# A change to a kernel

A Trainium2 kernel in raw Bass. Each change is traced through the code before it is run; then its result is given, and at the end why.

## The inputs

From the reference program:

~~~python
D_MODEL = 1024
BATCH = 1
SEQ = 256
DEPTH = 1
CHUNK = 64
Q_BLOCK = 128
NORM_EPS = 1e-6
MLA_HEADS = 8
MLA_Q_RANK = 384
MLA_KV_RANK = 256
MLA_NOPE = 64
MLA_ROPE = 32
MLA_QK_DIM = MLA_NOPE + MLA_ROPE
MLA_V = 64
ROPE_THETA = 10000.0
FOX_HEADS = 8
FOX_HEAD_DIM = 64
FOX_WIDTH = FOX_HEADS * FOX_HEAD_DIM
SSM_HEADS = 16
SSM_HEAD_DIM = 64
SSM_INNER = SSM_HEADS * SSM_HEAD_DIM
SSM_GROUPS = 2
SSM_STATE = 128
SSM_CONV = 4
SSM_XBC = SSM_INNER + 2 * SSM_GROUPS * SSM_STATE
D_FF = 2816
FFN_CONV = 3
N_BRANCH = 3
MLA_OUT = MLA_HEADS * MLA_V
MLA_IN = MLA_Q_RANK + MLA_KV_RANK + MLA_ROPE
FOX_IN = 3 * FOX_WIDTH + FOX_HEADS
SSM_IN = SSM_INNER + SSM_XBC + SSM_HEADS
GATE_IN = N_BRANCH * D_MODEL
D_IN = MLA_IN + FOX_IN + SSM_IN + GATE_IN
DEPTH_2 = 2
HEAD_DIM = 64
N_SB_HEADS = 12
SB_WIDTH = N_SB_HEADS * HEAD_DIM
N_MEM_HEADS = 4
MEM_WIDTH = N_MEM_HEADS * HEAD_DIM
MEM_TOKENS = 256
MIX_WIDTH = SB_WIDTH + MEM_WIDTH
POOL_WINDOWS = (2, 4, 8, 16)
SB_BLOCK = 128
def setup_inputs(seed=0):
    out = dict(first_inputs(seed))
    for name, value in second_inputs(seed + 1).items():
        if name != "x":
            out[name + "_2"] = value
    return out
def setup_inputs(seed=0):
    import zlib
    import numpy as np
    out = dict(_drawn_inputs(seed))
    spreads = {}
    factors = {'norm_mix_g': 3.321,
     'b_gate': 8.0,
     'mla_q_norm_g': 8.0,
     'mla_kv_norm_g': 8.0,
     'mla_q_gain': 8.0,
     'mla_k_gain': 8.0,
     'fox_q_gain': 8.0,
     'fox_k_gain': 8.0,
     'ssm_conv_b': 7.439,
     'ssm_D': 45.055,
     'ssm_norm_g': 5.024,
     'norm_ffn_g': 3.937,
     'ffn_conv_b': 8.0,
     'mem_norm_2': 8.0,
     'a_norm_mix_2': 3.907,
     'a_scale_2': 3.93,
     'a_w_mem_kv_2': 2.728,
     'a_norm_ffn_2': 3.438,
     'kv_norm_2': 14.472,
     'b_norm_mix_2': 8.0,
     'b_w_mem_kv_2': 2.925,
     'b_norm_ffn_2': 10.427}
    for name, (base, spread) in spreads.items():
        noise = np.random.default_rng([zlib.crc32(name.encode()), seed]).standard_normal(out[name].shape)
        drawn = base * np.exp(spread * noise) if base else spread * noise
        out[name] = __import__('jax').numpy.asarray(drawn.astype(out[name].dtype))
    for name, factor in factors.items():
        out[name] = (out[name] * factor).astype(out[name].dtype)
    return out
~~~

## The kernel

This version passes the check below. Parts that the changes do not touch are left out, as marked.

~~~python
from collections import Counter
from contextlib import ExitStack
import numpy as np
import concourse.bass as bass
from concourse import mybir
ALU = mybir.AluOpType
ACT = mybir.ActivationFunctionType
AX_X = mybir.AxisListType.X
F32 = mybir.dt.float32
I32 = mybir.dt.int32
F32R = mybir.dt.float32r
P = 128
S = 256
TT = S // P
DM = 1024
KC = DM // P
# ... lines 17 to 23 left out
SSM_XBC = 1536
N_XBC = SSM_XBC // P
SSM_H = 16
# ... lines 27 to 48 left out
def constants():
    at, parts = {}, []
# ... lines 51 to 53 left out
    zero = 0 * one
# ... lines 55 to 87 left out
    first = np.concatenate(parts, 1)
# ... lines 89 to 96 left out
def parameters(i):
    at, parts = {}, []
# ... lines 99 to 114 left out
    both = np.concatenate([cw, cb], 0)
# ... lines 116 to 119 left out
    put("A_log", np.broadcast_to(np.tile(i["ssm_A_log"][0], 2), (P, 2 * SSM_H)))
# ... lines 121 to 167 left out
def load_key(stage, i):
    if stage in ("uk", "uv"):
# ... lines 170 to 172 left out
    if stage == "uq":
        return "uq", i // 2
# ... lines 175 to 182 stand in the diff
    def late(name, groups):
        per = len(groups) // 4
        out = []
        for i in range(4):
            out += groups[per * i:per * i + per] + [("sq", name, i)]
            if i:
                out.insert(len(out) - 1 - (per > 1), ("ns", name, i - 1))
# ... lines 190 to 207 stand in the diff
        n = len(heads)
        out = [("G", *heads[0])]
# ... lines 210 to 215 stand in the diff
            out += [("G", *heads[t + 1])] if t + 1 < n else []
            out += fill(t)
        return out
    dense = [("g", "xbc", n) for n in range(6)] + [("g", "z", n) for n in range(4)]
    dense += [(("g", "gate", 4 + n), ("g", "brf", n))[m] for n in range(4) for m in (0, 1)]
    dense += [(("g", "gate", n), ("g", "brm", n))[m] for n in range(4) for m in (0, 1)]
# ... lines 222 to 249 left out
    heads = [("sb", h) for h in range(12)] + [("memb", h) for h in range(4)]
# ... lines 251 to 254 left out
STEPS = order()
# ... lines 256 to 261 left out
    group, load, last, s_use, t_use, o_use, normed, split = {}, {}, {}, {}, {}, {}, {}, {}
# ... lines 263 to 299 left out
SMALL = [s[1] for s in STEPS if s[0] == "nm" and s[1][1:].isdigit() and s[1] != "x1"]
SOFTMAX = ("fox", "mla", "mema", "memb")
GROUP, LOAD, LAST, S_USE, T_USE, O_USE, NORMED, SPLITS = number(STEPS)
# ... lines 303 to 319 left out
        before = BY_LOAD.get(LOAD[key] - RING)
        if before is not None and before not in SPLITS:
# ... lines 322 to 339 left out
def build(nc, cst_at, par_at, x_in, mem_in, pos_in, cst_in, cst2_in, par_in, w, out):
    with ExitStack() as ctx:
        def sb(name, shape, dt=F32):
            return ctx.enter_context(nc.sbuf_tensor(name, shape, dt))
        def sem(name):
            return ctx.enter_context(nc.semaphore(name))
        ring = sb("ring", [P, RING, SLOT])
        w_hi = sb("w_hi", [P, 2, SLOT], F32R)
        w_lo = sb("w_lo", [P, 2, SLOT], F32R)
        cst = sb("cst", [P, cst_in.shape[1]])
        par = sb("par", [P, par_in.shape[1]])
# ... lines 351 to 357 stand in the diff
        mvv = sb("mvv", [P, 2, TT, S])
        fdt = sb("fdt", [P, 4, 48])
        logf = sb("logf", [P, TT, FOX_H])
        adt = sb("adt", [P, TT, SSM_H])
        rT = sb("rT", [P, TT])
        expA = sb("expA", [P, 2 * SSM_H])
        halves = sb("halves", [P, 24 + 5 * N_XBC])
# ... lines 365 to 368 left out
        st = sb("st", [P, 2, 8])
        acc = sb("acc", [P, 2, 2 * S])
        sg = sb("sg", [P, 2, 2 * S])
        def zone():
            z = ExitStack()
            return z, lambda name, shape, dt=F32: z.enter_context(nc.sbuf_tensor(name, shape, dt))
        z, zb = zone()
        merged = zb("merged", [P, KC, S])
        vals = zb("vals", [P, 2, TT, FOX_W])
        fv = vals[:, 0, :, :]
        mv = vals[:, 1, :, :]
        fqk = zb("fqk", [P, 8, S])
        mqk = zb("mqk", [P, 16, S])
# ... lines 382 to 389 stand in the diff
        cqkv = xbc[:, 0:5, :]
        zs = mem
# ... lines 392 to 394 left out
        yssm = mqk[:, 0:8, :]
        gates3 = mqk[:, 8:16, :]
        z.close()
        z, zb = zone()
# ... lines 399 to 404 stand in the diff
        merged_h = zb("merged_h", [P, KC, S], F32R)
        merged_l = zb("merged_l", [P, KC, S], F32R)
        z.close()
        z, zb = zone()
# ... lines 409 to 411 left out
        z, zb = zone()
# ... lines 413 to 421 left out
        z, zb = zone()
# ... lines 423 to 427 left out
        banks = [ctx.enter_context(nc.psum_tensor(f"bank{b}", [P, 512], F32)) for b in range(RING)]
        Sb = [ctx.enter_context(nc.psum_tensor(f"S{b}", [P, 512], F32)) for b in range(2)]
        Tb = ctx.enter_context(nc.psum_tensor("T", [P, 512], F32))
        Ob = ctx.enter_context(nc.psum_tensor("O", [P, 512], F32))
        const_in = sem("const_in")
        x_here = [sem(f"x_here{i}") for i in range(4)]
# ... lines 434 to 437 left out
        s_done, t_done, o_done = sem("s_done"), sem("t_done"), sem("o_done")
# ... lines 439 to 447 left out
        small_ready = sem("small_ready")
        half_ready = sem("half_ready")
# ... lines 450 to 452 left out
        headed = sem("headed")
# ... lines 454 to 462 left out
        rest_in = sem("rest_in")
        head_hi = sem("head_hi")
# ... lines 465 to 470 stand in the diff
        stored = sem("stored")
        padded = sem("padded")
        def C(name, a=0, b=None):
            o, n = cst_at[name]
            which = cst
            if o >= cst.shape[1]:
                which, o = cst2, o - cst.shape[1]
            return which[:, o + a:o + (n if b is None else b)]
# ... lines 479 to 481 left out
        def Pm(name, c=0, p0=0, p1=P):
            o = par_at[name] + c
            return par[p0:p1, o:o + 1]
# ... lines 485 to 487 left out
        def flat(ap):
            return ap.rearrange("p a b -> p (a b)")
# ... lines 490 to 508 left out
        def head_io(k, h):
            hp = 64 * (h % 2)
            c = h // 2
            vs = slice(64 * h, 64 * h + 64)
            if k == "fox":
                return fqk[hp:hp + 64, c, :], fqk[hp:hp + 64, 4 + c, :], fv[:, :, vs], yf[:, c, :]
            if k == "mla":
                return mqk[0:QK, h, :], mqk[0:QK, 8 + h, :], mv[:, :, vs], ym[:, c, :]
            if k == "sb":
                return qk_sb[hp:hp + 64, c, :], qk_sb[hp:hp + 64, 6 + c, :], v_sb[:, :, vs], mix_sb[:, c, :]
            if k == "ssd":
                return None, None, xtok[:, :, vs], yssm[:, c, :]
            layer = 0 if k == "mema" else 1
            to = mixa[:, 6 + c, :] if k == "mema" else mix_sb[:, 6 + c, :]
            return (qma_ if k == "mema" else qm)[hp:hp + 64, c, :], mk[hp:hp + 64, layer, c, :], mvv[:, layer, :, vs], to
        def split_to(name):
            if name == "mixb":
                return [("kv_norm_2", xn2h, xn2l), ("b_norm_mix_2", xh, xl)]
            if name == "x1":
                return [("norm_mix_g", xrh, xrl)]
            return [(norm_io(name)[2], xh, xl)]
        def used(key):
            return (half_done, HALVES[key] + 1) if key in HALVES else (grouped, LAST[key] + 1)
        def sums_bank(name):
            return Tb if name == "ssm" else Sb[S_USE["nm", name] % 2]
        def stick_parts(h):
            both = (sc, G)[h % 2]
            return both[:, 0, 0:384], both[:, 1, 0:384]
        def halves_of(wide):
            return (0, wide // 2), (wide // 2, wide)
        def hid_parts(j):
            return (t[:, bass.ds(j, 1), :].rearrange("p o t -> p (o t)") for t in (hid_hi, hid_lo))
        block = ctx.enter_context(nc.Block())
# ... lines 542 to 551 stand in the diff
            done = {("min", 0)}
            def load(key):
                n = LOAD[key]
                src = w["ukv" if key[0] == "ukv" else key[0]][key[1]]
                if n >= RING:
                    before = BY_LOAD[n - RING]
                    sp.wait_ge(*((lo_ready, SPLITS[before] + 1) if before in SPLITS else used(before)))
                sp.dma_start(ring[:, n % RING, 0:src.shape[-1]], src).then_inc(landed[n % RING], 16)
            def ffn_loads(name):
# ... lines 561 to 564 left out
                with sp.Fori(1, NFF // RING) as it:
                    for u in range(RING):
                        sp.wait_ge(lo_ready, it * RING + (q0 + u - RING + 1))
                        sp.dma_start(ring[:, (n0 + u) % RING, :],
                                     src[bass.ds(it * RING + u, 1), :, :].rearrange("o p n -> (o p) n"))\
                          .then_inc(landed[(n0 + u) % RING], 16)
                for j in range(NFF // RING * RING, NFF):
# ... lines 572 to 577 stand in the diff
                    sp.dma_start(flat(mem[:, :, :]), mem_in).then_inc(mem_here, 16)
                elif s[0] == "g":
                    key = load_key(*s[1:])
# ... lines 581 to 584 left out
                elif s[0] == "ffn":
                    ffn_loads(s[1])
                    if s[1] == "1":
                        sp.wait_ge(normed, NORMED["ffn1"] + 4)
                        sp.dma_start(cst2[:, :], cst2_in).then_inc(cst2_here, 16)
            for i in range(4):
                sp.wait_ge(normed, NORMED["last"] + i + 1)
                sp.dma_start(out[:, 2 * i * S:2 * (i + 1) * S], flat(x[:, 2 * i:2 * i + 2, :])).then_inc(stored, 16)
            sp.wait_ge(stored, 64)
        @block.tensor
        def _(pe):
# ... lines 596 to 617 left out
            def three(out, w_of, x_of, ks, wait=None, stationary=True, whole=True, start=True, **kw):
# ... lines 619 to 628 left out
            def staggered(outs, w_of, x_of, first):
                for ks in (range(0, KC - 2), range(KC - 2, KC)):
                    for m, out in enumerate(outs):
# ... lines 632 to 638 stand in the diff
                if first is not None and len(parts) == 2:
                    return staggered([b[0:width, m * S:m * S + S] for m, (_, width) in enumerate(parts)],
                                     lambda m, a, k: W[a][:, k * wide + parts[m][0]:k * wide + sum(parts[m])],
                                     lambda a, k: xs[a][:, k, :], first)
                for m, (c0, width) in enumerate(parts):
                    if half not in (None, m):
# ... lines 645 to 651 stand in the diff
                W = split_parts(load_key(stage, i))
                b = banks[GROUP[stage, i] % RING]
                for tt in range(TT):
                    if half not in (None, tt):
# ... lines 656 to 660 left out
            def feature_major(stage, i, W, kc, wide, parts, src, first=None, kp=P):
                b = banks[GROUP[stage, i] % RING]
                for m, (c0, width, p0) in enumerate(parts):
                    for k in range(kc):
                        if first is not None and m == 0:
                            pe.wait_ge(*first(k))
                        last = mm(b[p0:p0 + width, m * S:m * S + S], W[0:kp, k * wide + c0:k * wide + c0 + width],
                                  src(k), start=(k == 0), stop=(k == kc - 1))
                return last
# ... lines 670 to 683 left out
            two = [(0, P, 0), (P, P, 0)]
            two3 = [(0, P), (P, P)]
            def ahead(i, m, k0):
# ... lines 687 to 690 left out
                if m == 0 and k0 < 6:
                    pe.wait_ge(headed, O_USE["sb", 5 if k0 else 3] + 1)
# ... lines 693 to 712 left out
            def group(stage, i, half=None):
# ... lines 714 to 716 left out
                if ("half", stage, i) in STEPS and half is None:
                    half = 1
# ... lines 719 to 722 left out
                W = ring[:, u % RING, :]
                raw = (xrh, xrl)
                if (stage, i) == ("min", 0):
                    for quarter in range(4):
                        pe.wait_ge(*((lo_ready, 1) if quarter == 3 else (head_low, quarter + 1)))
                        for m in range(2):
                            last = three(banks[g % RING][:, m * S:m * S + S],
                                         lambda a, k: (w_hi, w_lo)[a][:, 0, k * 256 + m * P:k * 256 + (m + 1) * P],
# ... lines 731 to 739 stand in the diff
                    last = feature3(stage, i, P + QK, [(0, P), (P, QK)], None, raw)
                elif stage == "fv":
                    last = token3(stage, i, 256)
                elif stage[:4] == "down":
                    base = FFN_BASE[stage[4]]
                    hidden = lambda k: (up_hid, base + k + 1)
                    for half in range(2):
                        parts = split_parts((stage, 2 * i + half))
# ... lines 748 to 768 left out
                elif stage == "memkv":
                    ms = lambda k: mem[:, k, :]
                    if i % 2 == 0:
                        last = feature_major(stage, i, W, KC, 256, two, ms, after("mem") if i == 0 else None)
# ... lines 773 to 782 stand in the diff
                    last = feature3(stage, i, 256, two3, (lambda k: (merged_lo, k // 2 + 1)) if i == 0 else None,
                                    (merged_h, merged_l))
                elif stage == "qma":
                    last = feature3(stage, i, 256, two3, after("mixa"))
# ... lines 787 to 795 left out
                elif stage == "outa":
                    if i == 0:
                        have("wg", 2)
                        pe.wait_ge(headed, O_USE["mema", 1] + 1)
# ... lines 800 to 806 left out
                elif stage in ("qq", "qmb"):
                    pe.wait_ge(normed, NORMED["mixb"] + KC)
                    last = feature3(stage, i, 256, two3, half=half)
                elif stage == "outb":
                    if i == 0:
                        pe.wait_ge(headed, O_USE["memb", 1] + 1)
# ... lines 813 to 819 left out
            def ffn(name):
                g0, q0 = GROUP["up" + name, 0], SPLITS["up" + name, 0]
                def up(u, it):
# ... lines 823 to 825 left out
                    W = w_hi[:, q % 2, :], w_lo[:, q % 2, :]
                    w_of = lambda m, a, k: W[a][:, k * 256 + m * P:k * 256 + (m + 1) * P]
                    x_of = lambda a, k: (xh, xl)[a][:, k, :]
                    halves = [banks[g % RING][:, m * S:(m + 1) * S] for m in range(2)]
                    if isinstance(it, int) and u == it == 0:
                        staggered(halves, w_of, x_of, after("ffn" + name)).then_inc(grouped, 1)
# ... lines 832 to 863 left out
            def norm_sums(s):
# ... lines 865 to 871 left out
                if name in SMALL:
                    lhs = C("blk") if width == 64 else Cp("ones", 0, QK, 0, QK)
                    half = SMALL.index(name) % 2
# ... lines 875 to 878 left out
            def scores(s):
# ... lines 880 to 891 left out
                if k == "fox":
                    if h == 0:
                        pe.wait_ge(normed, NORMED["f3"] + 1)
# ... lines 895 to 922 left out
            def turn(s):
# ... lines 924 to 940 left out
                blocks = [0, 1, 2] if k in ("fox", "mla") else [0, 2, 1, 3]
                for j, c in enumerate(blocks):
                    last = nc.tensor.transpose(b[:, j * P:(j + 1) * P], pr[:, r, c * P:(c + 1) * P], C("ident"))
                last.then_inc(t_done, 1)
            def values(s):
                _, k, h = s
                _, _, v, _ = head_io(k, h)
                if h % 2 == 0 and O_USE[k, h // 2] >= 1:
                    pe.wait_ge(headed, O_USE[k, h // 2])
                if k in SOFTMAX:
                    pe.wait_ge(t_free, T_USE["C", k, h] + 1)
                else:
                    n["weighted"] += 1
                    pe.wait_ge(weighted, n["weighted"])
                if k == "fox" and h == 0:
# ... lines 956 to 960 left out
                if k == "sb" and h % 4 == 0:
                    have("kv", h // 4)
                if k == "ssd" and h == 0:
                    pe.wait_ge(t_free, T_USE["xt", 3] + 1)
                p = pT[:, h % 2, :]
                hp = 64 * (h % 2)
                o = Ob[hp:hp + 64, :]
                mm(o[:, 0:S], v[:, 0, :], p[:, 0:S], start=True, stop=False)
                if k in ("mema", "memb"):
                    last = mm(o[:, 0:S], v[:, 1, :], p[:, S:2 * S], start=False, stop=True)
                else:
                    last = mm(o[:, P:S], v[:, 1, :], p[:, S:384], start=False, stop=True)
                last.then_inc(o_done, 1)
            pe.wait_ge(const_in, 32)
            for _ in range(12):
                mm(Ob[:, 0:P], C("ones"), C("ones"), start=True, stop=True)
            for s in STEPS:
# ... lines 978 to 1003 left out
                elif s[0] == "xt":
                    b = t_bank(s)
                    pe.wait_ge(finished, 6)
                    for j in range(4):
                        last = nc.tensor.transpose(b[:, j * P:(j + 1) * P],
                                                   xbc[:, 2 * s[1] + j // 2, (j % 2) * P:(j % 2 + 1) * P], C("ident"))
                    last.then_inc(t_done, 1)
# ... lines 1011 to 1017 stand in the diff
                    last.then_inc(t_done, 1)
                elif s[0] == "rt":
# ... lines 1020 to 1031 left out
        def _(act):
# ... lines 1033 to 1044 left out
            def high(raw, q, wait_landed, wait_used=None):
# ... lines 1046 to 1048 left out
                for a, e in halves_of(raw.shape[-1]):
                    A(w_hi[:, q % 2, a:e], raw[:, a:e], ACT.Copy).then_inc(hi_ready, 1)
            def head_high(i):
                act.wait_ge(landed[0] if i == 3 else head_in[i], 16)
                a, e = i * SLOT // 4, (i + 1) * SLOT // 4
                A(w_hi[:, 0, a:e], ring[:, 0, a:e], ACT.Copy).then_inc(hi_ready if i % 2 else head_hi, 1)
# ... lines 1055 to 1061 left out
            def group(stage, i):
# ... lines 1063 to 1070 left out
                if stage in copies:
# ... lines 1072 to 1075 left out
                    if stage == "kv":
                        for tt in range(TT):
                            last = A(v_sb[:, tt, i * S:(i + 1) * S], b[:, tt * S:(tt + 1) * S], ACT.Identity,
                                     bias=C("zero"), scale=rT[:, tt:tt + 1])
# ... lines 1080 to 1087 left out
                    A(to, pair, ACT.Copy).then_inc(free, 1)
                elif stage in ("xbc", "z", "gate"):
# ... lines 1090 to 1099 left out
                    if stage == "xbc":
                        if i == 0:
                            act.wait_ge(half_ready, 1)
                        for m in range(2):
                            c = 2 * i + m
                            last = A(acc[:, r, m * S:(m + 1) * S], b[:, m * S:(m + 1) * S], ACT.Identity,
                                     bias=halves[:, 24 + c:25 + c], scale=half_tap(c, 3))
# ... lines 1107 to 1109 left out
                        A(sg[:, r, :], acc[:, r, :], ACT.Tanh, bias=C("zero")).then_inc(tanhed, 1)
# ... lines 1111 to 1148 left out
            def squares(name, i=None):
# ... lines 1150 to 1172 left out
                if i is None:
                    A(sqr[0:p, 0:ch * S].rearrange("p (c t) -> p c t", c=ch), src[:, 0:ch, :], ACT.Square,
                      bias=Cp("zero", 0, p)).then_inc(squared, 1)
                    return
                if i >= 2:
                    act.wait_ge(sq_added, 3 * n["wide"] + 1)
                A(sqr[:, i % 2 * 2 * S:(i % 2 + 1) * 2 * S], flat(src[:, 2 * i:2 * i + 2, :]), ACT.Square,
                  bias=C("zero")).then_inc(sq_part, 1)
                if name == "last":
                    act.wait_ge(sq_part, 4 * n["wide"] + i + 1)
# ... lines 1183 to 1190 left out
            def norm_rstd(s):
# ... lines 1192 to 1204 left out
                if name == "cq":
                    act.wait_ge(again_t, 4)
                    act.wait_ge(evacuated[GROUP["min2", 0] % RING], GROUP["min2", 0] // RING + 1)
                A(rstd[0:p, 0:cols], lnv[0:p, 0:cols], ACT.Exp, bias=Cp("zero", 0, p), scale=-0.5)\
                    .then_inc(rstd_ready, 1)
            def raw_high(i):
                act.wait_ge(x_here[i], 16)
# ... lines 1212 to 1218 left out
            def head_exp(s):
# ... lines 1220 to 1223 left out
                if k == "ssd":
# ... lines 1225 to 1228 left out
                    A(pr[:, r, 0:384], b[:, 0:384], ACT.Exp, bias=C("zero")).then_inc(s_free[u % 2], 1)
                elif k == "sb":
# ... lines 1231 to 1237 left out
                    A(log, log, ACT.Ln, bias=C("one")).then_inc(exped, 1)
                else:
# ... lines 1240 to 1244 left out
                    for j, (a, e) in enumerate(edges):
                        last = A(pr[:, r, a:e], b[:, a:e] if memory else sc[:, r, a:e], ACT.Exp,
                                 bias=st[:, r, j:j + 1], scale=SC64 if memory else 1.0,
                                 accum_out=st[:, r, 2 + j:3 + j])
                    last.then_inc(s_free[u % 2] if memory else exped, 1)
            def head_turn(s):
# ... lines 1251 to 1254 left out
                if n["heads"] >= 2:
                    act.wait_ge(o_done, n["heads"] - 1)
# ... lines 1257 to 1260 left out
                A(pT[:, r, 0:cols], Tb[:, 0:cols], ACT.Copy).then_inc(t_free, 1)
            def stick_exp(s):
# ... lines 1263 to 1267 left out
                A(pT[:, h % 2, 0:384], pr[:, h % 2, 0:384], ACT.Exp, bias=C("zero")).then_inc(weighted, 1)
            def head_out(s):
                _, k, h = s
                n["heads"] += 1
# ... lines 1272 to 1278 stand in the diff
                def up(j, u, it):
                    g = g0 + u
                    bank, free = banks[g % RING], evacuated[g % RING]
                    r = u % 2
                    def parts():
# ... lines 1284 to 1291 left out
                    if conv:
                        if not (isinstance(j, int) and j < 2):
                            act.wait_ge(hid_t, it * RING + (u - 1))
                        for m in range(2):
                            o = par_at["ffn_conv"] + 4 * m
                            last = A(acc[:, r, m * S:(m + 1) * S], pr[:, r, m * S:(m + 1) * S], ACT.Identity,
                                     bias=par[:, bass.ds(j * 8 + o + 3, 1)], scale=par[:, bass.ds(j * 8 + o + 2, 1)])
# ... lines 1299 to 1301 left out
                    else:
                        A(sg[:, r, 0:S], acc[:, r, 0:S], ACT.Silu, bias=C("zero")).then_inc(up_silu, 1)
                def conv_silu(u, it):
                    act.wait_ge(tapped, it * 2 * RING + (2 * u + 2))
                    A(sg[:, u % 2, 0:S], acc[:, u % 2, 0:S], ACT.Silu, bias=C("zero")).then_inc(up_silu, 1)
# ... lines 1307 to 1310 left out
                        up(it * RING + u, u, it)
                for j in range(NFF // RING * RING, NFF):
# ... lines 1313 to 1325 stand in the diff
                    g = GROUP["min2", 0]
                    act.wait_ge(evacuated[g % RING], g // RING + 1)
                    own(A(mqk[NOPE:QK, 9:16, :], mqk[NOPE:QK, 8, :].unsqueeze(1).to_broadcast([ROPE, 7, S]), ACT.Copy))
# ... lines 1329 to 1352 left out
                elif s[0] == "ft":
                    act.wait_ge(f_y, 1)
                    A(fdt[:, 1, :], fdt[:, 1, :], ACT.Exp, bias=C("zero"), scale=-1.0).then_inc(f_e, 1)
                    act.wait_ge(f_u, 1)
                    A(fdt[:, 3, :], fdt[:, 2, :], ACT.Ln, bias=C("zero")).then_inc(f_l, 1)
                elif s[0] == "rt":
                    act.wait_ge(t_done, T_USE[s] + 1)
                    A(rT[:, :], Tb[:, 0:2 * P:P], ACT.Copy).then_inc(t_free, 1)
# ... lines 1361 to 1370 left out
        def _(dve):
            n = Counter()
            V = nc.vector
            stt = V.scalar_tensor_tensor
# ... lines 1375 to 1385 left out
            def low(raw, q, it, count):
# ... lines 1387 to 1395 left out
            def splits(g, behind=None):
                for key in split_at(g, behind):
# ... lines 1398 to 1400 left out
                    low(ring[:, u % RING, 0:w[key[0]].shape[-1]], q, 0, q + 1)
            def pair(ap, i):
                return flat(ap[:, 2 * i:2 * i + 2, :])
# ... lines 1404 to 1410 stand in the diff
                dve.wait_ge(t_free, use)
                yf_ = y.rearrange("p (t c) -> p t c", t=2)[:, :, 0:FOX_H]
                own(V.tensor_scalar(yf_, yf_, -1.0, None, ALU.mult))
                stt(e, y, -1.0, y, ALU.mult, ALU.max).then_inc(f_y, 1)
                dve.wait_ge(f_e, 1)
                V.tensor_scalar(u, e, 1.0, None, ALU.add).then_inc(f_u, 1)
# ... lines 1417 to 1422 left out
                dve.wait_ge(small_ready, 1)
# ... lines 1424 to 1452 left out
            def merged_low(i):
                dve.wait_ge(merged_hi, i + 1)
                V.tensor_tensor(flat(merged_l[:, 2 * i:2 * i + 2, :]), pair(merged, i),
                                flat(merged_h[:, 2 * i:2 * i + 2, :]), ALU.subtract).then_inc(merged_lo, 1)
            def factor(wide, p=P):
                return rstd[0:p, 0:S].unsqueeze(1).to_broadcast([p, 2, wide])
            def group(stage, i):
# ... lines 1460 to 1490 left out
                if stage == "xbc":
# ... lines 1492 to 1506 left out
                    stt(pair(xbc, i), sg[:, r, :], 1.0, acc[:, r, :], ALU.add, ALU.mult).then_inc(finished, 1)
# ... lines 1508 to 1515 left out
                elif stage in ("brm", "brf", "brs"):
# ... lines 1517 to 1521 left out
                    gate = pair(gates3, i) if stage == "brs" else sg[:, (n["fin"] - 1) % 2, :]
# ... lines 1523 to 1591 left out
            def add_squares(name, i):
# ... lines 1593 to 1601 left out
                V.tensor_tensor(total[:, :], sqr[:, 0:2 * S] if i == 1 else total[:, :],
                                sqr[:, 0:2 * S] if i == 2 else sqr[:, 2 * S:4 * S], ALU.add).then_inc(sq_added, 1)
# ... lines 1604 to 1624 left out
            def again(i):
                def rest(i):
                    dve.wait_ge(again_hi, i + 1)
                    V.tensor_tensor(pair(xl, i), sqr[:, i % 2 * 2 * S:(i % 2 + 1) * 2 * S], pair(xh, i),
                                    ALU.subtract).then_inc(again_lo, 1)
# ... lines 1630 to 1639 left out
            def head_probs(s):
# ... lines 1641 to 1644 left out
                if k == "ssd":
                    dve.wait_ge(s_free[u % 2], u // 2 + 1)
                    if n["heads"] >= 2:
                        dve.wait_ge(o_done, n["heads"])
# ... lines 1649 to 1663 left out
                else:
                    dve.wait_ge(s_done, u + 1)
                    if k in ("mema", "memb"):
                        own(V.tensor_reduce(st[:, r, 0:2], b[:, :].rearrange("p (a t) -> p a t", a=2), AX_X, ALU.max,
                                            negate=True))
                        V.tensor_scalar(st[:, r, 0:2], st[:, r, 0:2], SC64, None, ALU.mult).then_inc(masked, 1)
                        dve.wait_ge(s_free[u % 2], u // 2 + 1)
                        edges = [(0, S), (S, 2 * S)]
                    else:
                        stt(sc[:, r, 0:384], b[:, 0:384], SC64 if k == "fox" else SC_MLA,
                            C("m_fox" if k == "fox" else "m_mla"), ALU.mult, ALU.add).then_inc(s_free[u % 2], 1)
# ... lines 1675 to 1694 left out
            def head_out(s):
                _, k, h = s
                n["heads"] += 1
                if k != "ssd" or h % 2 == 0:
                    return
                c = h // 2
                dve.wait_ge(o_done, n["heads"])
                stt(yssm[:, c, :], xbc[:, c, :], Pm("ssm_D", c), Ob[:, 0:S], ALU.mult, ALU.add).then_inc(headed, 1)
                dve.wait_ge(headed, O_USE[k, c] + 1)
                V.tensor_tensor(yssm[:, c, :], yssm[:, c, :], zs[:, c, :], ALU.mult).then_inc(summed, 1)
            def ffn(name):
                conv = name == "1"
                g0, n0, q0 = GROUP["up" + name, 0], LOAD["up" + name, 0], SPLITS["up" + name, 0]
                base = FFN_BASE[name]
                def up(j, u, it):
# ... lines 1710 to 1712 left out
                    def parts():
# ... lines 1714 to 1736 left out
                def hidden(j, u, it):
# ... lines 1738 to 1742 left out
                    hi, lo = hid_parts(j)
                    V.tensor_copy(hi, h).then_inc(hid_high, 1)
                    dve.wait_ge(hid_high, it * RING + (base + u + 1))
                    V.tensor_tensor(lo, h, hi, ALU.subtract).then_inc(up_hid, 1)
# ... lines 1747 to 1751 left out
                if conv:
                    dve.wait_ge(up_hid, NFF // RING * RING)
# ... lines 1754 to 1766 stand in the diff
                    softplus()
                elif s[0] == "ffn":
# ... lines 1769 to 1785 left out
                elif s[0] == "rope":
# ... lines 1787 to 1798 left out
                    V.tensor_tensor(part, part, tg[rows, 0, :], ALU.add).then_inc(roped, 1)
                elif s[0] == "cb":
                    u = S_USE[s]
                    dve.wait_ge(s_done, u + 1)
                    V.tensor_tensor(cbm[:, s[1], :], Sb[u % 2][:, 0:384], C("k_incl"), ALU.mult)\
# ... lines 1804 to 1809 stand in the diff
                    head_out(s)
        @block.gpsimd
        def _(pool):
            n = Counter()
            Q = nc.gpsimd
            def decays(s):
                _, k, h = s
# ... lines 1817 to 1823 stand in the diff
                    pool.wait_ge(s_done, S_USE["A", k, h - 2] + 1 if h >= 2 else S_USE["A", "fox", FOX_H - 2 + h] + 1)
                v = logf if k == "fox" else adt
# ... lines 1826 to 1829 left out
            def up(j, u, it):
                r = u % 2
                h = sg[:, r, S:2 * S]
                hi, lo = hid_parts(j)
# ... lines 1834 to 1838 left out
                Q.tensor_tensor(lo, h, hi, ALU.subtract).then_inc(up_hid, 1)
# ... lines 1840 to 1846 left out
def kernel(**inputs):
# ... lines 1848 to 1853 left out
    par_at, par = parameters(i)
# ... lines 1855 to 1868 left out
~~~

## The check

Each version is built for the chip and then run in the instruction-level simulator with its race detector on. The run must end, and the outputs must be finite and agree with the reference within bounds. A version can fail by a data race, a semaphore race, a deadlock, NaN or inf, wrong values, a read of memory that it has not written, or a refusal by the build. The simulator fills memory that was never written with NaN and refuses most reads of bytes that still belong to an earlier tile.

## Change 1, to the kernel above

~~~diff
--- before.py
+++ after.py
@@ -175,8 +175,9 @@
     if stage[:4] == "down":
         return stage, 2 * i + 1
     return stage, i
-SPLIT = ("min", "min2", "fqk", "fv", "xbc", "z", "gate", "brs", "out1", "qma", "pool",
+SPLIT = ("min", "min2", "fqk", "fv", "xbc", "z", "gate", "brm", "brf", "brs", "out1", "qma", "pool",
          "kk", "kv", "qq", "qmb")
+BRANCHES = ("fox", "mla")
 def order():
     def norm(name):
         return [(k, name, i) for i in range(4) for k in ("sq", "ns")] + [("nm", name)]
@@ -190,18 +191,18 @@
         return out
     def down(n):
         return [("g", f"down{n}", c) for c in range(KC)]
-    st = [("raw", 0), ("head", 0), ("raw", 1), ("head", 1), ("sq", "x1", 0), ("raw", 2), ("head", 2), ("sq", "x1", 1)]
-    st += [("raw", 3), ("head", 3), ("sq", "x1", 2), ("sq", "x1", 3), ("first",), ("ns", "x1", 0), ("nm", "x1")]
-    st += [("again", 0), ("again", 1), ("g", "min", 0), ("again", 2), ("again", 3), ("g", "min", 1), ("g", "min2", 0)]
+    st = [(k, i) for i in range(4) for k in ("raw", "head")] + [("first",)] + [("sq", "x1", i) for i in range(4)]
+    st += [("ns", "x1", 0), ("nm", "x1"), ("again", 0), ("again", 1), ("g", "min", 0), ("again", 2), ("again", 3)]
+    st += [("g", "min", 1), ("g", "min2", 0)]
     st += [("rest",), ("sq", "cq"), ("g", "fqk", 0), ("nm", "cq"), ("sq", "ckv"), ("kr",), ("g", "fqk", 1), ("nm", "ckv")]
     st += [("trig", 0), ("sq", "f0"), ("g", "fqk", 2), ("nm", "f0"), ("trig", 1)] + [("sq", "mem", i) for i in range(4)]
     st += [("g", "uq", 0), ("g", "uq", 1), ("sq", "f1"), ("sq", "m0"), ("g", "fqk", 3), ("ns", "mem", 0), ("ns", "mem", 3), ("nm", "mem")]
-    st += [("nm", "f1"), ("ft",), ("trig", 2), ("trig", 3), ("sin",)]
-    st += [("g", "uq", 2), ("nm", "m0"), ("sq", "f2"), ("sq", "m1"), ("g", "uq", 3), ("g", "fv", 0), ("nm", "f2")]
-    st += [("rope", 0), ("nm", "m1"), ("sq", "f3"), ("sq", "m2"), ("g", "fv", 1), ("nm", "f3")]
-    st += [("rope", 1), ("nm", "m2"), ("sq", "m3"), ("g", "memkv", 0), ("rope", 2)]
-    st += [("g", "uk", 0), ("nm", "m3"), ("g", "uk", 1), ("sq", "m4"), ("g", "uk", 2), ("g", "uk", 3), ("rope", 3)]
-    st += [("nm", "m4"), ("sq", "m5"), ("g", "uv", 0), ("g", "uv", 1)]
+    st += [("nm", "f1"), ("ft",), ("trig", 2)]
+    st += [("g", "uq", 2), ("nm", "m0"), ("sq", "f2"), ("sq", "m1"), ("g", "uq", 3), ("g", "fv", 0), ("trig", 3)]
+    st += [("nm", "f2"), ("nm", "m1"), ("sq", "f3"), ("sq", "m2"), ("sin",), ("g", "fv", 1), ("nm", "f3")]
+    st += [("rope", 0), ("sq", "m3"), ("g", "memkv", 0), ("nm", "m2"), ("rope", 1)]
+    st += [("g", "uk", 0), ("nm", "m3"), ("g", "uk", 1), ("sq", "m4"), ("g", "uk", 2), ("g", "uk", 3), ("rope", 2)]
+    st += [("nm", "m4"), ("sq", "m5"), ("g", "uv", 0), ("g", "uv", 1), ("rope", 3)]
     for t in range(5, 8):
         st += [("g", "memkv", t - 4), ("rope", t - 1), ("nm", f"m{t}")] + ([("sq", f"m{t + 1}")] if t < 7 else [])
     def ticks(heads, fill):
@@ -210,6 +211,7 @@
         for t in range(n + 2):
             out += [("A", *heads[t])] if t < n else []
             out += [("D", *heads[t - 2])] if t >= 2 else []
+            out += [("L", *heads[t - 2])] if t >= 2 and heads[t - 2][0] in BRANCHES and heads[t - 2][1] % 2 else []
             out += [("C", *heads[t - 1])] if 1 <= t <= n else []
             out += [("B", *heads[t])] if t < n else []
             out += [("E", *heads[t - 1])] if 1 <= t <= n else []
@@ -351,7 +353,9 @@
         x = sb("x", [P, KC, S])
         xh = sb("xh", [P, KC, S], F32R)
         xl = sb("xl", [P, KC, S], F32R)
-        sqr = sb("sqr", [P, 4 * S])
+        with ExitStack() as z:
+            sqr = z.enter_context(nc.sbuf_tensor("sqr", [P, 4 * S], F32))
+        yfl = sb("yfl", [P, 4, S], F32R)
         lnv = sb("lnv", [P, 2 * S])
         rstd = sb("rstd", [P, 2 * S])
         mk = sb("mk", [P, 2, 2, S])
@@ -382,8 +386,7 @@
         xbc = zb("xbc", [P, N_XBC, S])
         mem = zb("mem", [P, KC, S])
         cbm = zb("cbm", [P, 2, 384])
-        yf = zb("yf", [P, 4, S])
-        ym = fv.rearrange("p t (a s) -> p (t a) s", a=2)
+        yf = zb("yf", [P, 4, S], F32R)
         pos = sg[:, 0, :].bitcast(I32)
         trig = merged[:, 0:4, :].rearrange("p (a c) t -> p a (c t)", a=2)
         tg = merged[:, 4:8, :].rearrange("p (a c) t -> p a (c t)", a=2)
@@ -399,6 +402,12 @@
         zb("hole0", [P, 3 * KC, S])
         xrh = zb("xrh", [P, KC, S], F32R)
         xrl = zb("xrl", [P, KC, S], F32R)
+        z.close()
+        z, zb = zone()
+        zb("hole2", [P, KC, S])
+        ym = zb("ym", [P, 4, S], F32R)
+        zb("hole3", [P, 20, S])
+        yml = zb("yml", [P, 4, S], F32R)
         z.close()
         z, zb = zone()
         zb("hole1", [P, KC, S])
@@ -465,6 +474,7 @@
         head_in, head_low = [sem(f"head_in{i}") for i in range(3)], sem("head_low")
         sq_part, sq_added = sem("sq_part"), sem("sq_added")
         t_ready, xh_ready = sem("t_ready"), sem("xh_ready")
+        y_high = sem("y_high")
         hid_t, hid_high = sem("hid_t"), sem("hid_high")
         cst2_here = sem("cst2_here")
         tapped = sem("tapped")
@@ -542,10 +552,8 @@
         @block.sync
         def _(sp):
             sp.dma_start(cst[:, 0:EARLY], cst_in[:, 0:EARLY]).then_inc(const_in, 16)
-            sp.dma_start(par[:, :], par_in).then_inc(const_in, 16)
+            sp.dma_start(par[:, 0:KC], par_in[:, 0:KC]).then_inc(const_in, 16)
             for i in range(4):
-                sp.dma_start(flat(x[:, 2 * i:2 * i + 2, :]), x_in[:, i * 2 * S:(i + 1) * 2 * S])\
-                  .then_inc(x_here[i], 16)
                 a = i * SLOT // 4
                 sp.dma_start(ring[:, 0, a:a + SLOT // 4], w["min"][0][:, a:a + SLOT // 4])\
                   .then_inc(landed[0] if i == 3 else head_in[i], 16)
@@ -572,6 +580,7 @@
                     load((stage, j))
             for s in STEPS:
                 if s == ("rest",):
+                    sp.dma_start(par[:, KC:], par_in[:, KC:]).then_inc(rest_in, 16)
                     sp.dma_start(cst[:, EARLY:], cst_in[:, EARLY:]).then_inc(rest_in, 16)
                     sp.dma_start(pos[NOPE:QK, :], pos_in).then_inc(pos_here, 16)
                 elif s == ("sq", "cq"):
@@ -632,7 +641,7 @@
                         last = three(out, lambda a, k: w_of(m, a, k), x_of, ks, first if m == 0 else None,
                                      whole=ks[-1] == KC - 1, start=m == 0, skip_group_check=True)
                 return last
-            def feature3(stage, i, wide, parts, first=None, xs=None, half=None):
+            def feature3(stage, i, wide, parts, first=None, xs=None, half=None, ks=range(KC)):
                 xs = xs or (xh, xl)
                 W = split_parts(load_key(stage, i))
                 b = banks[GROUP[stage, i] % RING]
@@ -645,7 +654,7 @@
                         continue
                     last = three(b[0:width, m * S:m * S + S],
                                  lambda a, k: W[a][:, k * wide + c0:k * wide + c0 + width],
-                                 lambda a, k: xs[a][:, k, :], range(KC), first if m == 0 else None)
+                                 lambda a, k: xs[a][:, k, :], ks, first if m == 0 else None)
                 return last
             def token3(stage, i, wide, first=None, xs=None, half=None):
                 xs = xs or (xh, xl)
@@ -731,9 +740,10 @@
                                          lambda a, k: raw[a][:, k, :], range(2 * quarter, 2 * quarter + 2),
                                          (lambda k: (normed, k // 2 + 1)) if m == 0 else None,
                                          whole=quarter == 3, start=m == 0, skip_group_check=True)
+                elif stage == "min":
+                    feature3(stage, i, 256, two3, None, raw, 0)
                     total_sums(("ns", "x1", 3))
-                elif stage == "min":
-                    last = feature3(stage, i, 256, two3, None, raw)
+                    last = feature3(stage, i, 256, two3, None, raw, 1)
                 elif stage in ("fqk", "xbc", "z", "gate"):
                     last = feature3(stage, i, 256, two3, after("again") if (stage, i) == ("fqk", 0) else None, None, half)
                 elif stage == "min2":
@@ -773,10 +783,10 @@
                     else:
                         last = token_major(stage, i, W, KC, 256, ms)
                 elif stage in ("brm", "brf"):
-                    y, o = (ym, O_USE["mla", 3]) if stage == "brm" else (yf, O_USE["fox", 3])
+                    ys, o = ((ym, yml), O_USE["mla", 3]) if stage == "brm" else ((yf, yfl), O_USE["fox", 3])
                     if i == 0:
                         pe.wait_ge(headed, o + 1)
-                    last = feature_major(stage, i, W, 4, 256, two, lambda k: y[:, k, :])
+                    last = feature3(stage, i, 256, two3, None, ys, ks=range(4))
                 elif stage == "brs":
                     last = feature3(stage, i, 256, two3, after("ssm") if i == 0 else None)
                 elif stage == "out1":
@@ -1011,7 +1021,7 @@
                 elif s[0] == "ft":
                     b = t_bank(s)
                     have("min2", 0)
-                    pe.wait_ge(rest_in, 16)
+                    pe.wait_ge(rest_in, 32)
                     for tt in range(TT):
                         last = nc.tensor.transpose(b[:, tt * 24:(tt + 1) * 24], acc[0:24, 0, tt * P:(tt + 1) * P],
                                                    Cp("ident", 0, 24, 0, 24))
@@ -1272,7 +1282,7 @@
                 if k == "ssd" or h % 2 == 0:
                     return
                 act.wait_ge(o_done, n["heads"])
-                A(head_io(k, h)[3], Ob[:, 0:S], ACT.Copy).then_inc(headed, 1)
+                A(head_io(k, h)[3], Ob[:, 0:S], ACT.Copy).then_inc(y_high if k in BRANCHES else headed, 1)
             def ffn(name):
                 conv = name == "1"
                 g0, n0, q0 = GROUP["up" + name, 0], LOAD["up" + name, 0], SPLITS["up" + name, 0]
@@ -1313,13 +1323,18 @@
                     up(j, j % RING, j // RING)
                 if conv:
                     conv_silu((NFF - 1) % RING, (NFF - 1) // RING)
+            for i in range(4):
+                nc.scalar.dma_start(flat(x[:, 2 * i:2 * i + 2, :]), x_in[:, i * 2 * S:(i + 1) * 2 * S])\
+                    .then_inc(x_here[i], 16)
             exp_and_ln()
             act.wait_ge(const_in, 32)
-            A(expA[:, :], par[:, par_at["A_log"]:par_at["A_log"] + 2 * SSM_H], ACT.Exp, bias=C("zero"))\
-                .then_inc(small_ready, 1)
             for s in STEPS:
                 if s[0] == "g":
                     group(*s[1:])
+                elif s[0] == "rest":
+                    act.wait_ge(rest_in, 32)
+                    A(expA[:, :], par[:, par_at["A_log"]:par_at["A_log"] + 2 * SSM_H], ACT.Exp, bias=C("zero"))\
+                        .then_inc(small_ready, 1)
                 elif s[0] == "raw":
                     raw_high(s[1])
                 elif s[0] == "kr":
@@ -1404,7 +1419,6 @@
             def softplus():
                 use = T_USE["ft",] + 1
                 dve.wait_ge(t_done, use)
-                dve.wait_ge(rest_in, 16)
                 y, e, u, l = (fdt[:, j, :] for j in range(4))
                 o = par_at["fdt_bias"]
                 V.tensor_tensor(y, Tb[:, 0:48], par[:, o:o + 48], ALU.add).then_inc(t_free, 1)
@@ -1754,13 +1768,15 @@
                     for j in range(NFF // RING * RING, NFF):
                         hidden(j, j % RING, j // RING)
             dve.wait_ge(const_in, 32)
-            for o, name, wide in ((0, "b_gate", 24), (24, "ssm_conv_b", N_XBC), (24 + N_XBC, "ssm_conv_w", 4 * N_XBC)):
-                last = V.tensor_scalar(halves[:, o:o + wide], par[:, par_at[name]:par_at[name] + wide], 0.5, None,
-                                       ALU.mult)
-            last.then_inc(half_ready, 1)
             for s in STEPS:
                 if s[0] == "g":
                     group(*s[1:])
+                elif s[0] == "rest":
+                    dve.wait_ge(rest_in, 32)
+                    for o, name, wide in ((0, "b_gate", 24), (24, "ssm_conv_b", N_XBC), (24 + N_XBC, "ssm_conv_w", 4 * N_XBC)):
+                        last = V.tensor_scalar(halves[:, o:o + wide], par[:, par_at[name]:par_at[name] + wide], 0.5, None,
+                                               ALU.mult)
+                    last.then_inc(half_ready, 1)
                 elif s[0] == "trig":
                     angles_(s[1])
                 elif s[0] == "ft":
@@ -1804,6 +1820,11 @@
                         .then_inc(s_free[u % 2], 1)
                 elif s[0] == "B":
                     head_probs(s)
+                elif s[0] == "L":
+                    n["low"] += 1
+                    dve.wait_ge(y_high, n["low"])
+                    lo = (yfl if s[1] == "fox" else yml)[:, s[2] // 2, :]
+                    V.tensor_tensor(lo, Ob[:, 0:S], head_io(*s[1:])[3], ALU.subtract).then_inc(headed, 1)
                 elif s[0] == "C":
                     head_stick(s)
                 elif s[0] == "D":
@@ -1817,7 +1838,7 @@
                 if k not in ("fox", "ssd"):
                     return
                 if n["G"] == 0:
-                    pool.wait_ge(rest_in, 16)
+                    pool.wait_ge(rest_in, 32)
                     pool.wait_ge(f_ready, 1)
                 n["G"] += 1
                 if h >= 2 or k == "ssd":
~~~

### Trace

1. Hunks in order.
- `SPLIT` gains `brm`, `brf`; `BRANCHES` is new.
- `order()`: all `raw`/`head` come first, then `first`, then the x1 squares; `trig 3`, `sin`, the `nm m*` and the ropes move; an `L` step is added after `D`.
- `sqr` sits in a scope that closes, and `yfl` (4·S words, F32R) follows it; `yf` becomes F32R.
- A new zone holds `ym` and `yml`; new semaphore `y_high`.
- `par` is loaded as columns 0:KC (`const_in`) and KC: (`rest_in`); the x loads move to the ACT queue.
- `feature3` gets `ks`; `total_sums` moves into `min` 1; `brm`/`brf` use three products.
- `rest_in` waits become 32; `expA` and `halves` move to the `rest` step.
- ACT's `head_out` raises `y_high` for the branches; DVE's `L` raises `headed`.

2. Addresses of the zone, in units of S words. `merged` 0–8, `vals` 8–16 (2·2·512 = 2048 = 8·256), `fqk` 16–24, `mqk` 24–40. In the new zone hole2 is 0–8, `ym` 8–12 (exactly `fv`, as before), hole3 12–32 and `yml` 32–36, which is `mqk[:, 8:12, :]`. Those are the MLA keys of heads 0–3 and also `gates3[:, 0:4]`. The zone grows nothing. `yfl` takes the same 4 KiB per partition that `sqr` released.

3. Does `yml` overwrite live keys? Chunk c is written at `("L","mla",2c+1)` and destroys key c. For c=0 that is key 0, after head 1's values. For c=3 it is key 3, after head 7's. The chain is PE `scores(c)`, PE `values(2c+1)`, `o_done`, ACT copy, `y_high`, DVE subtract. The matmuls complete in program order, as the Trainium skill's TensorE page states, so key c has been read. Closed.

4. Does `ym` overwrite live `fv`? The first write follows `values` of MLA head 1 through `o_done`; all fox values were issued earlier on PE provided the fox ticks come first. This range is unchanged. Closed by `act.wait_ge(o_done, n["heads"])`.

5. Can a gate write to `gates3` land on `yml` before `brm` reads it? `gates3` feeds only `brs`. `dense` lists gates 4–7 with `brf` and 0–3 with `brm`, whose gate is `sg[:, (n["fin"] - 1) % 2, :]`. The remaining gates lie in left-out lines. If they follow `brm` 3, the gate matmul comes after the `brm` matmuls on PE, and its completion orders the write. Nothing printed places them earlier; no fault is shown.

6. `yfl` against `sqr`. All `sq m*` and `nm m*` up to m7 precede the ticks. The first `L` write is at fox head 1, several engine hand-offs later. DVE has passed `nm m7` by then, and that needs the PE sums that read `sqr`. The next printed square name that could matter is `ssm`, which depends on `yssm`, written by the SSD heads. `brf` reads are in `dense`. Their exact place is unseen, but PE order puts them ahead of SSD values if dense is spent first. No printed conflict.

7. `headed` and `y_high`. ACT `D` for odd fox and MLA heads gives 4+4 = 8 increments of `y_high`. `L` is emitted under the same condition, `BRANCHES` and odd, so `n["low"]` runs 1 to 8. `headed` still gets one increment per pair. For fox head 2, `values` waits for `headed` 1, raised by `L` of head 1. At tick 3 the order is A3, D1, L1, C2, B3, E2, so DVE meets L1 before anything of head 2's probabilities. D1 on ACT needs `o_done` of PE's `values` of head 1, issued in PE's own D1 of tick 3. No cycle. The next pair's PE wait orders a DVE increment before the next engine's, so the switch to ACT for `mema` is also ordered.

8. Operands of `L`: `Ob[:, 0:S]` in PSUM, `yf` or `ym` in SBUF, output SBUF F32R. One PSUM input is within the Trainium skill's PSUM rule. ACT has finished reading bank O when `y_high` arrives, so the two do not collide, and PE writes O next only after `headed`. `hi` is fully written across 128 partitions, since `Ob` holds both heads.

9. `brf` with `ks=range(4)`: the weights are 4·256 = 1024 columns. `low` takes `w[key[0]].shape[-1]` and `high` halves `raw.shape[-1]`, so both follow the width. W is addressed to 3·256+256 = 1024. `three` takes a `ks` already used in partial ranges with `whole`; its body is left out. SP recycles the ring slot on `lo_ready` for split keys. Both read sides of y are written before `headed`, and `brf` waits `O_USE+1` when i=0. Closed on the printed lines.

10. `total_sums` within `min` 1: can `nm x1` block the split that PE needs? PE now must have `min` 1 split before the sums, whereas ACT and DVE meet `nm x1` before `("g","min",0)`. If `min` 1 were split in the group step, PE would wait on `lo_ready` 2 and ACT on the sums: a cycle. The `head` steps split `min` 0 in four quarters (`head_high`), w_hi has two slots, and a separate `("first",)` step exists and is moved ahead of the squares. Its body is left out; a first split into slot 1 is the only free work it could carry. The cycle is possible but not shown.

11. `feature3` is called twice for `min` 1, with half 0 and 1. Each skips the other by `if half not in (None, m)`. The half-group steps already call `split_parts` twice per key. The start of half 1 clears bits of a bank whose half 0 is complete, which is harmless. `total_sums` works outside this bank.

12. `par`. Before `rest` the only gain needed is `norm_mix_g`, which `raw` uses. Columns 0:KC are exactly 8; whether the gain lies first is in left-out lines. Everything later follows `rest`, where both ACT and DVE wait 32 = two DMAs × 16. SP reaches `rest` after `min` 0, 1 and `min2`, loads below RING = 4 that need no wait (8 banks less S, S, T, O). No deadlock. The printed 16-waits are all raised to 32 or removed; `softplus` is covered by DVE's `rest` wait.

13. `small_ready` and `half_ready` are still raised once each, before `ft` and before `xbc`. DVE `softplus` and ACT `xbc` are after `rest` in every stream.

14. x loads on ACT: four DMAs, each with its own semaphore `x_here[i]`, and full increments are awaited. HWDGE from ACT is allowed.

15. Reordered small norms. SMALL stays f0, f1, m0, f2, m1, f3, m2, m3, m4, m5, m6, m7, so parities do not change. `sq m3` (parity 1) now precedes `nm m2` (parity 0), but `nm f3` (parity 1) is done. At most two are open, as with f1/m0. Rope 0 follows `nm m0` and `sin`; rope 1 follows `nm m2`, rope 2 `nm m3`, rope 3 `nm m4`. `trig 3` precedes `sin`. `pos` in `sg` is not rewritten before `xbc` by any printed line.

16. x1 squares after `first`: ACT at i=2 waits `sq_added` 1, given by DVE at its `sq` 1 step, which follows `raw`, `head` and `first` that ACT has already served. No cycle.

17. Weighing: the unseen risks are the split of `min` 1 (step 10), the position of the `gates3` writers (step 5) and the column of the gain (step 12). None is shown to fail. The riskiest new access is `yml` over the MLA keys, closed by `dve.wait_ge(y_high, n["low"])` behind `o_done`. The forecast is a pass.

Verdict before the run: it passes the check (chance of passing: 73 in 100).

### Result

The version passed the check. It also gave the right result on a Trainium2 chip.

## Why change 1 passed

A near version failed with a data race:

~~~text
PsumBankConflict: PSUM bank conflict (core 0): DVE READ(O) and the earlier PE WRITE(O) both use PSUM bank 7, partitions 0-31, and nothing orders them: the earlier instruction is PE instruction #819 and engine DVE is only synchronized with PE instructions through #764.
Prior Instruction I-1469 :  PE Matmult out=[dt.float32@O_set+384:[[512, 64], [1, 128]]] in=[dt.float32@pT_set+256:[[1024, 128], [1, 128]], dt.float32@vals_set+640:[[2048, 128], [1, 64]]] start_tensor_calc=False stop_tensor_calc=True tile_size=(128, 64) tile_position=(0, 0)  update:S[o_done]++1
[cut]
~~~

From that version to this one (the hunks that bear on the fault; 3 others are left out):

~~~diff
--- before.py
+++ after.py
@@ -542,7 +542,4 @@
         def sums_bank(name):
             return Tb if name == "ssm" else Sb[S_USE["nm", name] % 2]
-        def o_half(k, h):
-            a = O_USE[k, h // 2] % 2 * S
-            return Ob[:, a:a + S]
         def stick_parts(h):
             both = (sc, G)[h % 2]
@@ -959,6 +956,6 @@
                 _, k, h = s
                 _, _, v, _ = head_io(k, h)
-                if h % 2 == 0 and O_USE[k, h // 2] >= 2:
-                    pe.wait_ge(headed, O_USE[k, h // 2] - 1)
+                if h % 2 == 0 and O_USE[k, h // 2] >= 1:
+                    pe.wait_ge(headed, O_USE[k, h // 2])
                 if k in SOFTMAX:
                     pe.wait_ge(t_free, T_USE["C", k, h] + 1)
@@ -978,5 +975,5 @@
                 p = pT[:, h % 2, :]
                 hp = 64 * (h % 2)
-                o = o_half(k, h)[hp:hp + 64, :]
+                o = Ob[hp:hp + 64, :]
                 mm(o[:, 0:S], v[:, 0, :], p[:, 0:S], start=True, stop=False)
                 if k in ("mema", "memb"):
@@ -1828,5 +1825,5 @@
                     dve.wait_ge(y_high, n["low"])
                     lo = (yfl if s[1] == "fox" else yml)[:, s[2] // 2, :]
-                    V.tensor_tensor(lo, o_half(*s[1:]), head_io(*s[1:])[3], ALU.subtract).then_inc(headed, 1)
+                    V.tensor_tensor(lo, Ob[:, 0:S], head_io(*s[1:])[3], ALU.subtract).then_inc(headed, 1)
                 elif s[0] == "C":
                     head_stick(s)
~~~

The most exposed place is PSUM bank `O`. The new `L` step makes DVE read `Ob[:, 0:S]` a second time, after ACT's copy, so the bank stays in use longer. What protects it is `pe.wait_ge(headed, O_USE[k, h // 2])` in `values`. `L` now raises `headed`, so PE starts a new pair only after the previous pair's subtract has completed.

The near version alternated two column halves (`o_half`) and waited only from use 2 on, for `O_USE[k, h // 2] - 1`. The named PE write fits that. `O_set+384` is column 128 of half 1 and `vals_set+640` is token tile 1, columns from 128, so it is fox head 2, use 1, where no `headed` wait existed. The DVE `READ(O)` is likely the `L` of fox head 1, on half 0. The columns are disjoint but the bank and partitions are shared.

The deciding rule is in the Trainium skill's PSUM page and in the message: two engines conflict on a bank and quadrant even at disjoint columns. Moving `L` ahead of `C` and `B` adds no wait on PE, so by the code that hunk is not the protection. That split was not run.

The trace in hindsight. The forecast was right. Steps 7 and 8 decided it: "PE writes O next only after `headed`" closes the bank that the near version left open, though step 17 ranked `yml` as the greater risk.

Step 7 has a false clause: "DVE meets L1 before anything of head 2's probabilities". `B` runs on `heads[t]`, so B2 falls in tick 2 and L1 in tick 3; L1 precedes B3 and E2. The conclusion stands.

Steps 5, 6, 10, 11 and 12 rested partly on left-out lines. The pass settles the possible `min` 1 cycle and shows no harm from the `gates3` writers, the reuse of `sqr` bytes by `yfl`, or the gain's column in `par`.

To carry over. When a change adds a second engine's read of a PSUM accumulator, check that the next matmul into that bank waits for the last reader. Splitting the bank by columns does not replace that wait.
